# A change to a kernel

A Trainium2 kernel in raw Bass. Each change is traced through the code before it is run; then its result is given, and at the end why.

## The inputs

From the reference program:

~~~python
D_MODEL = 1024
BATCH = 1
SEQ = 512
DEPTH = 2
HEAD_DIM = 64
N_HEADS_A = D_MODEL // (2 * HEAD_DIM)
N_KV_GROUPS = 2
HEADS_PER_GROUP = N_HEADS_A // N_KV_GROUPS
A_WIDTH = N_HEADS_A * HEAD_DIM
KV_WIDTH = N_KV_GROUPS * HEAD_DIM
ROPE_DIM = HEAD_DIM // 4
ROPE_THETA = 500000.0
CMP_BLOCK = 32
CMP_STRIDE = 16
CMP_HIDDEN = 2 * HEAD_DIM
SEL_BLOCK = 64
SEL_TOPK = 16
WINDOW = 512
Q_CHUNK = 128
N_BRANCH = 3
CONV_WIDTH = 3
B_WIDTH = D_MODEL - A_WIDTH
P_IN = A_WIDTH + 6 * KV_WIDTH + N_BRANCH * N_HEADS_A + 3 * B_WIDTH
POOL_WINDOWS = (2, 4, 8, 16)
POOL_GROUP = D_MODEL // len(POOL_WINDOWS)
D_FF = 2816
N_EVEN = (DEPTH + 1) // 2
N_ODD = DEPTH // 2
EPS = 1e-6
NEG = -1e30
kernel_name = 'hybrid_nsa_shortconv_pool_macaron'
_drawn_inputs = setup_inputs
def setup_inputs(seed: int = 0) -> dict:
    key = jax.random.key(seed)
    ks = jax.random.split(key, 20)
    f32 = jnp.float32
    def nrm(k, shape, fan_in):
        return jax.random.normal(k, shape, f32) * (fan_in ** -0.5)
    def gain(k, shape):
        return 1.0 + 0.02 * jax.random.normal(k, shape, f32)
    x = jax.random.normal(ks[0], (BATCH, SEQ, D_MODEL), f32)
    positions = jnp.broadcast_to(jnp.arange(SEQ, dtype=jnp.int32), (BATCH, SEQ))
    return {
        'x': x,
        'positions': positions,
        'ffn_norm': gain(ks[1], (DEPTH, 2, D_MODEL)),
        'ffn_w_gate': nrm(ks[2], (DEPTH, 2, D_MODEL, D_FF), D_MODEL),
        'ffn_w_up': nrm(ks[3], (DEPTH, 2, D_MODEL, D_FF), D_MODEL),
        'ffn_w_down': nrm(ks[4], (DEPTH, 2, D_FF, D_MODEL), D_FF),
        'mix_norm': gain(ks[5], (DEPTH, D_MODEL)),
        'hyb_w_in': nrm(ks[6], (N_EVEN, D_MODEL, P_IN), D_MODEL),
        'hyb_q_norm': gain(ks[7], (N_EVEN, HEAD_DIM)),
        'hyb_k_norm': gain(ks[8], (N_EVEN, N_BRANCH, HEAD_DIM)),
        'hyb_cmp_pos': 0.02 * jax.random.normal(ks[9], (N_EVEN, 2, CMP_BLOCK, HEAD_DIM), f32),
        'hyb_cmp_w1': nrm(ks[10], (N_EVEN, 2, CMP_BLOCK * HEAD_DIM, CMP_HIDDEN), CMP_BLOCK * HEAD_DIM),
        'hyb_cmp_w2': nrm(ks[11], (N_EVEN, 2, CMP_HIDDEN, HEAD_DIM), CMP_HIDDEN),
        'hyb_conv_w': nrm(ks[12], (N_EVEN, CONV_WIDTH, B_WIDTH), CONV_WIDTH),
        'hyb_w_out': nrm(ks[13], (N_EVEN, A_WIDTH + B_WIDTH, D_MODEL), A_WIDTH + B_WIDTH),
        'pool_w': nrm(ks[14], (N_ODD, len(POOL_WINDOWS), POOL_GROUP, POOL_GROUP), POOL_GROUP),
        'pool_scale': 0.5 + 0.05 * jax.random.normal(ks[15], (N_ODD, D_MODEL), f32),
    }
def setup_inputs(seed=0):
    import zlib
    import numpy as np
    out = dict(_drawn_inputs(seed))
    spreads = {}
    factors = {'ffn_norm': 3.444,
     'hyb_q_norm': 8.0,
     'hyb_k_norm': 8.0,
     'hyb_cmp_pos': 8.0,
     'pool_scale': 8.0}
    for name, (base, spread) in spreads.items():
        noise = np.random.default_rng([zlib.crc32(name.encode()), seed]).standard_normal(out[name].shape)
        drawn = base * np.exp(spread * noise) if base else spread * noise
        out[name] = jnp.asarray(drawn.astype(out[name].dtype))
    for name, factor in factors.items():
        out[name] = (out[name] * factor).astype(out[name].dtype)
    return out
~~~

## The kernel

This version passes the check below. Parts that the changes do not touch are left out, as marked.

~~~python
from contextlib import ExitStack
import numpy as np
import concourse.bass as bass
from concourse import mybir
F32 = mybir.dt.float32
F32R = mybir.dt.float32r
BF16 = mybir.dt.bfloat16
I32 = mybir.dt.int32
ALU = mybir.AluOpType
ACT = mybir.ActivationFunctionType
AX_X = mybir.AxisListType.X
P = 128
T = 512
D = 1024
KD = D // P
# ... lines 16 to 18 left out
DH = 64
HEADS = 8
NQ = 4
NC = 31
NCP = 32
# ... lines 24 to 31 left out
FIRST, LAST = 2, KF // 2 - 1
STEPS = LAST - FIRST + 1
FORMS = 7
HALVES = STEPS - 1
TAIL_TILES = KF - 2 * HALVES
H = T // 2
WP = KD * P
# ... lines 39 to 58 left out
def u_last(ffn, d):
    return u_form(ffn, LAST, FORMS + d) + (ffn == 2 and d == KD - 1)
# ... lines 61 to 64 left out
def step_landed_by(ffn, s):
    each = 128 * len(range(FIRST + (s - FIRST) % 2, LAST + 1, 2)) + 32
# ... lines 67 to 73 left out
for ffn in range(4):
# ... lines 75 to 95 left out
STATS = ["x0", "x1", "ks", "kw", "q0", "q1", "q2", "kc", "q3", "x2", "x3", "x4", "x5"]
AUX = ["gains", "rows", "t_vs", "t_vw", "t_gates", "t_hid", "w2", "rot_kc", "t_vc"]
LAST_P = 23
ROTATED = {"ks": (0, 1), "kw": (1, 1), "q0": (0, 2), "q3": (0, 5)}
OUT_PARTS = ((0, 2), (2, 4), (4, 6), (6, 7))
R_FFN, R_MIX, R_PSC, R_CONV, R_QN, R_KN, R_POS, N_ROWS = 0, 32, 48, 56, 68, 69, 72, 104
# ... lines 102 to 132 left out
        for at, many in ((0, w), (N_BAND, counts)):
            c[:, N_CONST + at + BAND_AT[g]:N_CONST + at + BAND_AT[g] + P - 1 + w] = inside / many - (later == 0)
    return c
def circle_parts():
    out, rest = [], 2 * np.pi
    for bits in (9, 20):
        part = np.floor(rest * 2.0 ** bits) / 2.0 ** bits
# ... lines 140 to 148 left out
def build(nc, A, out):
    with ExitStack() as ctx:
        def sb(name, shape, dt=F32, where=ctx):
            return where.enter_context(nc.sbuf_tensor(name, shape, dt))
        def sem(name):
            return ctx.enter_context(nc.semaphore(name))
        consts = sb("consts", [P, N_CONST])
        ident_b = sb("ident_b", [P, P], BF16)
        ones_r = sb("ones_r", [P, P], F32R)
        mask_b = sb("mask_b", [P, P + NQ * NCP], BF16)
        cols = sb("cols", [P, N_ROWS])
        x_t = sb("x_t", [P, KD * T])
# ... lines 161 to 168 stand in the diff
        w_lo = sb("w_lo", [P, 3 * WP], F32R)
        with ExitStack() as at_sums:
            ss_parts = sb("ss_parts", [P, 2, T], F32R, at_sums)
        work = sb("work", [P, 2, T])
        scratch = sb("scratch", [P, 4, T])
        work2, sq, ss, ms = (scratch[:, i, :] for i in range(4))
        rstd = sb("rstd", [P, T])
        cos_t = sb("cos_t", [P, TE])
        sin_t = sb("sin_t", [P, TE])
        w2_raw = sb("w2_raw", [P, 2, 2, DH])
        half = sb("half", [P, 1])
        token = sb("token", [P, 80])
        sums_t, root_t, rstd_t, one_col, eps_q_col = (token[:, a:b] for a, b in ((0, 8), (8, 12), (12, 16), (16, 17), (17, 18)))
        ang, turns, step_ = sin_t[:, 0:T], cos_t[:, 0:T], raw[:, 3, KH2 * P - T:KH2 * P]
        eps_col = sb("eps_col", [P, 1])
        with ExitStack() as once:
            x_in = sb("x_in", [P, NQ, D], F32, once)
            sb("before_rows", [P, 4 * WP], F32, once)
            rows = sb("rows", [N_ROWS, P], F32, once)
            pos_i = sb("pos_i", [P, T], I32, once)
            pos_f = sb("pos_f", [P, T], F32, once)
# ... lines 190 to 196 stand in the diff
                turn_lo = sb("turn_lo", [P, KD * T], F32R, turn_ctx)
            spare = sb("spare", [P, 2 * KD * T], F32, form_ctx)
        with ExitStack() as mix_ctx:
            def mb(name, shape, dt=F32):
                return sb(name, shape, dt, mix_ctx)
# ... lines 202 to 234 left out
        ps_s = ctx.enter_context(nc.psum_tensor("ps_s", [P, 4, T], F32))
        ps_y = ctx.enter_context(nc.psum_tensor("ps_y", [P, 2, T], F32))
        ps_stat = ctx.enter_context(nc.psum_tensor("ps_stat", [P, T], F32))
        ps_aux = ctx.enter_context(nc.psum_tensor("ps_aux", [P, T], F32))
# ... lines 239 to 261 left out
        x_ready = sem("x_ready")
# ... lines 263 to 271 left out
        gate_scaled = sem("gate_scaled")
# ... lines 273 to 277 left out
        aux_done = sem("aux_done")
# ... lines 279 to 341 left out
        t_made = sem("t_made")
        xt_hi_ready = sem("xt_hi_ready")
# ... lines 344 to 359 left out
        part_added = sem("part_added")
# ... lines 361 to 369 left out
        def weight(w, n, first, end):
            return w[:, W_AT[n] + first:W_AT[n] + end]
# ... lines 372 to 390 left out
        def split_shapes(n):
# ... lines 392 to 398 left out
            if n in U_GROUP:
                return mix_at(U_GROUP.index(n)), lambda w: w
            return raw[:, SLOT[n], 0:BLOCKS[n] * P], lambda w: w
        def q_of(ffn, s):
            return STEPS * ffn + s - FIRST
        def turn_at(f):
# ... lines 405 to 421 stand in the diff
        def differences(c):
            return (spare[:, 2 * WP:4 * WP], pair_gu[:, :, :, :].rearrange("p a b c -> p (a b c)"))[c].rearrange(
                "p (t k c) -> p t k c", t=4, k=2)
        def tile_of(tensor, d):
            return tensor[:, bass.ds(d * T, T)]
        turned_banks = [ps_y[:, 0, :], ps_y[:, 1, :], ps_stat[:, :], ps_s[:, 3, :], ps_s[:, 1, :], ps_aux[:, :],
                        ps_y[:, 0, :], ps_y[:, 1, :]]
        squared_tokens = [work[:, 0, :], work[:, 1, :], *(scratch[:, i, :] for i in range(4)), rstd[:, :], cos_t[:, 0:T]]
# ... lines 430 to 439 left out
        def f32(ap):
            return ap.bitcast(F32)
# ... lines 442 to 458 left out
        def _(sp):
# ... lines 460 to 509 left out
            def load_last(ffn, half):
                sp.wait_ge(lo_ready, u_form(ffn, LAST - 1 + half, 6) + 1)
                w = A["ffn_w_down"][ffn // 2, ffn % 2][:, half * 4 * P:(half + 1) * 4 * P]
                each = TAIL_TILES // 2
# ... lines 514 to 590 left out
            for first, end in OUT_PARTS:
                sp.wait_ge(out_copied, end)
                sp.dma_start(out[0, :, first * P:end * P].rearrange("(q p) f -> p q f", p=P),
                             out_rows[:, :, first * P:end * P]).then_inc(out_stored, 16)
            sp.wait_ge(end_copied[1], 1)
            sp.dma_start(out[0, 2 * P:4 * P, D - P:D].rearrange("(q p) f -> p q f", p=P),
                         out_rows[:, 2:4, D - P:D]).then_inc(out_stored, 16)
            sp.wait_ge(out_stored, 16 * (len(OUT_PARTS) + 2))
        @block.tensor
        def _(pe):
            mm = nc.tensor.matmul
            def three(bank, hi, lo, x_hi, x_lo, first, last, **kw):
                mm(bank, hi, x_hi, start=first, stop=False, **kw)
                mm(bank, hi, x_lo, start=False, stop=False, **kw)
                return mm(bank, lo, x_hi, start=False, stop=last, **kw)
            def stat(index, weights, source, cols_=T):
                at_least(pe, ms_ready, index)
                mm(ps_stat[:, 0:cols_], weights, source, start=True, stop=True).then_inc(stat_done, 1)
            def total_stat(version):
# ... lines 610 to 612 left out
                mm(ps_stat[:, :], ones_r[:, :], ss_parts[:, 1, :], start=False, stop=True).then_inc(stat_done, 1)
            def high_first(bank, n, tiles, x_hi, x_lo, k0, first):
                pe.wait_ge(hi_ready, n + 1)
                for k in tiles:
                    hi = weight(w_hi, n, k * P, (k + 1) * P)
# ... lines 618 to 620 left out
                for k in tiles:
                    mm(bank, weight(w_lo, n, k * P, (k + 1) * P), tile_of(x_hi, k0 + k), start=False, stop=False)
            def first_unit():
                for place, k in enumerate(FIRST_ORDER):
                    if place == 2:
                        turn_x(NQ - 1, range(4, KD - 1))
                        for q in range(NQ):
                            turn_x(q, (KD - 1,))
                    hi, lo = (weight(w, 0, k * P, (k + 1) * P) for w in (w_hi, w_lo))
# ... lines 630 to 643 stand in the diff
                    if midway and k == midway[0]:
                        midway[1]()
# ... lines 646 to 652 stand in the diff
                for u in range(4):
                    n, f = U_FFN[ffn] + 4 * i + u, 2 * i + u // 2
                    at_least(pe, up_scaled if u % 2 else gate_scaled, 4 * ffn + f - 1)
                    fresh = peeled and u == 0
                    if peeled and version == 0:
# ... lines 658 to 660 left out
                        if u >= 2:
                            pe.wait_ge(x_ready, COPY_ORDER.index(4 if u == 2 else 3) + 1)
                    if peeled and version == 5 and u < 2:
                        if u == 0:
# ... lines 665 to 671 stand in the diff
                            spread_rstd()
                            turn_rows()
            def first_pair(n):
# ... lines 675 to 682 stand in the diff
                        block_of(m, k)
                for m in range(2):
                    for k in range(KD // 2, KD):
                        if m == 0:
                            pe.wait_ge(xg_lo_ready, KD * XG_OF[5] + k + 1)
                        last_mm = block_of(m, k)
                    last_mm.then_inc(unit_done, 1)
            def spread_rstd():
                pe.wait_ge(const_landed, 16)
                pe.wait_ge(diag_ready, 1)
                for q in range(NQ):
                    last_mm = mm(ps_stat[:, q * P:(q + 1) * P], ones, work2[:, q * P:(q + 1) * P], start=True, stop=True)
                last_mm.then_inc(stat_done, 1)
            def turn_rows():
                pe.wait_ge(rows_landed, 16 * 8)
                pe.wait_ge(x_ready, COPY_ORDER.index(5) + 1)
                nc.tensor.transpose(ps_aux[:, 0:N_ROWS], rows[:, :], ident[0:N_ROWS, 0:N_ROWS]).then_inc(aux_done, 1)
            def leave(d):
                pe.wait_ge(x_ready, KD * 6 + d + 1)
                at_least(pe, out_copied, d - 3)
                for q in range(NQ):
                    t = nc.tensor.transpose(ps_s[:, d % 4, q * P:(q + 1) * P], x_t[:, d * T + q * P:d * T + (q + 1) * P],
                                            ident)
                t.then_inc(out_turned, 1)
            def leave_last():
                for h in range(2):
                    pe.wait_ge(x_ready, KD * 7 + h)
                    pe.wait_ge(out_copied, 4 + h)
                    for q in range(2):
                        at = (KD - 1) * T + (2 * h + q) * P
                        t = nc.tensor.transpose(ps_s[:, 3 - 3 * h, q * P:(q + 1) * P], x_t[:, at:at + P], ident)
# ... lines 714 to 720 stand in the diff
                return mm(bank, token_lo, w_h, start=False, stop=k == 1)
            def mix_group(g):
                pe.wait_ge(lo_ready, U_GROUP[g] + 1)
                pe.wait_ge(xg_lo_ready, KD * XG_OF[4] + 2 * g + 2)
                for b in range(NQ):
                    for k in range(2):
                        last_mm = mix(g, b, k)
                last_mm.then_inc(unit_done, 1)
# ... lines 729 to 735 stand in the diff
                    pe.wait_ge(last_folded, q)
                elif m == 1:
# ... lines 738 to 749 left out
                    pe.wait_ge(xt_lo_ready, 2 * ffn + 2)
                pe.wait_ge(lo_ready, n + 1)
# ... lines 752 to 764 stand in the diff
                r, c = h // 2, ffn
                if r == 0:
# ... lines 767 to 769 left out
                for i in range(2):
                    n = u_half(ffn, h, i)
                    if h:
                        pe.wait_ge(part_added, 4 * HALVES * c + 4 * (h - 1) + 2 * i + 2)
                    pe.wait_ge(lo_ready, n + 1)
                    for e in range(2):
                        for k in range(4):
                            at, f = (2 * k + e) * P, turn_at(4 * r + k)
                            last_mm = three(half_bank(2 * i + e), weight(w_hi, n, at, at + P), weight(w_lo, n, at, at + P),
                                            turn_hi[:, f:f + T], turn_lo[:, f:f + T], k == 0, k == 3)
                    last_mm.then_inc(unit_done, 1)
            def last_round(ffn, version_out):
                c = ffn
                def blocks(d, tiles):
# ... lines 784 to 802 stand in the diff
                        leave(KD - 3)
                        leave(KD - 2)
# ... lines 805 to 808 left out
                    if ffn == 3:
                        leave(d - 2)
# ... lines 811 to 823 left out
            nc.tensor.transpose(ps_aux[:, 0:R_MIX], rows[0:R_MIX, :], ident[0:R_MIX, 0:R_MIX]).then_inc(aux_done, 1)
            def turn_x(q, tiles):
                pe.wait_ge(x_landed[NQ * (tiles[0] // 4) + q], 16)
                for d in tiles:
                    if d == 5 and q == 0:
                        pe.wait_ge(aux_free, 1)
                    if d >= 6 and q == 0:
                        pe.wait_ge(x_ready, COPY_ORDER.index(d - 6) + 1)
# ... lines 832 to 842 left out
            def aux_start(name, i=0):
                pe.wait_ge(aux_free, AUX.index(name) + i)
# ... lines 845 to 854 left out
            def gates():
                pe.wait_ge(proj_scaled, 3)
                pe.wait_ge(gate_w_ready, 1)
                for k in range(KD):
                    group = slice(k % 4 * 32, k % 4 * 32 + 32)
                    last_mm = mm(ps_s[group, 2, :], gate_w[:, k, :], tile_of(x_t, k), start=k < 4, stop=k >= 4)
                last_mm.then_inc(gates_done, 1)
            def turn_gates():
                aux_start("t_gates")
                pe.wait_ge(proj_scaled, 7)
                for q in range(NQ):
                    last_mm = mm(ps_aux[:, q * 24:(q + 1) * 24], vt[:, q * P:(q + 1) * P], select, start=True, stop=True)
                last_mm.then_inc(aux_done, 1)
            def compress():
# ... lines 869 to 872 left out
                for h in range(2):
                    for k in range(KD):
                        for c in range(2):
                            at = c * 2 * T + (h * KD + k) * 2 * NCP
                            last_mm = mm(ps_s[c * DH:(c + 1) * DH, 3, 0:P], qf[:, at:at + 2 * NCP], w1_raw[:, c, h, k * P:(k + 1) * P],
# ... lines 878 to 896 left out
            def project_four(b, i, extra=None, fresh=False):
                for u in range(4):
                    project(U_LOOP + 4 * b + u, i, 8 + 4 * b + u,
                            midway=(5, lambda: head_stat("q3" if b else "q0", sq[:, :], i)) if u == 1 else
# ... lines 901 to 1029 left out
            def from_attention(d):
                n = U_OUT + d
                for k in range(4):
                    last_mm = three(ps_s[:, 2 + d % 2, :], weight(w_hi, n, k * P, (k + 1) * P),
# ... lines 1034 to 1047 left out
            def token_sums():
                pe.wait_ge(token_total, 1)
                for b in range(NQ):
                    last_mm = mm(ps_aux[:, b:b + 1], ss[:, b * P:(b + 1) * P], one_col, start=True, stop=True)
                last_mm.then_inc(stat_done, 1)
            def band_product(d):
                g, bank = d // 2, band_banks[d]
# ... lines 1055 to 1062 left out
                for b in range(NQ):
                    cols_ = band(g, b)
                    last_mm = mm(bank[:, b * P:b * P + cols_.shape[1]], z_t[:, b, d * P:(d + 1) * P], cols_, start=b == 0,
# ... lines 1066 to 1092 left out
        def _(act):
            def copy(dst, src):
                return nc.scalar.copy(dst, src)
            def split(n, i=0):
                n += 4 * i
                at_least(act, unit_done, n - 2)
                if n in FORM_OF:
                    ffn, s, m = FORM_OF[n]
                    if m in MADE_AS and s == FIRST:
                        act.wait_ge(s_made, 4 * ffn + MADE_AS[m])
                    elif m in MADE_AS:
                        act.wait_ge(s_summed[s % 2], summed_by(ffn, s, MADE_AS[m]))
                    else:
                        act.wait_ge(step_landed[(s - FIRST) % 2], step_landed_by(ffn, s))
                elif n in HALF_OF:
                    act.wait_ge(half_landed, half_landed_by(*HALF_OF[n][:2]))
                elif n in LAST_OF:
                    ffn, d = LAST_OF[n]
                    act.wait_ge(step_landed[(LAST - 1 + d // 4 - FIRST) % 2], last_landed_by(ffn, d))
                elif n in U_GROUP:
                    act.wait_ge(mix_landed, 16 * 4)
                else:
                    act.wait_ge(raw_landed[SLOT[n]], landed_by(n))
                source, shaped = split_shapes(n)
                copy(shaped(weight(w_hi, n, 0, BLOCKS[n] * P)), source).then_inc(hi_ready, 1)
            def negate(ffn, s):
                act.wait_ge(step_landed[(s - FIRST) % 2], step_landed_by(ffn, s))
                a21 = quarter_row(s, 1, 0)
                nc.scalar.activation(a21, a21, ACT.Copy, scale=-1.0).then_inc(negated, 1)
                act.wait_ge(lo_ready, u_form(ffn, s - 1, 3) + 1)
                if s - 1 == FIRST:
                    act.wait_ge(s_made, 4 * ffn + 3)
# ... lines 1125 to 1138 stand in the diff
                act.wait_ge(ss_step, KD * (version + 1))
                copy(ss_parts[:, 0, :], ss[:, :]).then_inc(ss_hi_ready, 1)
            def root(name, width, cols_=T, i=0):
                index = STATS.index(name) + i
                act.wait_ge(stat_done, index + 1)
                at_least(act, root_ready, index)
                query = name[0] == "q"
                nc.scalar.activation(ms[:, 0:cols_], ps_stat[:, 0:cols_], ACT.Sqrt, scale=1.0 if query else 1.0 / width,
                                     bias=eps_q_col if query else eps_col[:, :]).then_inc(ms_ready, 1)
            def scale_x(ffn, c, gain):
                x = x_t[:, :].rearrange("p (h k c) -> p h k c", h=2, k=4)
                for h in range(2):
                    for k in range(2):
                        at = gain + 4 * h + 2 * c + k
                        last = nc.scalar.activation(scaled_x(c)[:, h, k, :], x[:, h, 2 * c + k, :], ACT.Copy,
                                                    scale=cols[:, at:at + 1])
# ... lines 1155 to 1161 stand in the diff
                    act.wait_ge(gate_scaled, f + u + 1)
                    nc.scalar.activation(work[:, u % 2, :], work[:, u % 2, :], ACT.Silu).then_inc(silu_ready, 1)
                def high(u):
                    act.wait_ge(a_ready, f + u + 1)
                    copy(tile_of(turn_hi, u), work[:, u % 2, :]).then_inc(act_hi_ready, 1)
# ... lines 1167 to 1204 left out
            def last_high(ffn):
                act.wait_ge(a_ready, 4 * ffn + 4)
                copy(tile_of(turn_hi, 3), work[:, 1, :]).then_inc(act_hi_ready, 1)
# ... lines 1208 to 1210 left out
            def pair_high(ffn, s):
                at = turn_at(2 * s)
                act.wait_ge(pair_product, q_of(ffn, s) + 1)
                copy(turn_hi[:, at:at + 2 * T], work[:, :, :].rearrange("p a t -> p (a t)")).then_inc(turn_hi_ready, 1)
            def snapshot(ffn, s, m):
# ... lines 1216 to 1218 left out
                copy(kept(m), form_banks(m).rearrange("p j (l c) -> p j l c", l=2)).then_inc(snapped, 1)
            def step(ffn, s):
# ... lines 1221 to 1240 left out
                    split(n + 10)
                if ffn == 0 and s == LAST - 2:
# ... lines 1243 to 1250 stand in the diff
                        split(u_last(ffn, d) + 3)
                    if ffn < 3:
                        take_x(version_out, d, gain, d % 2)
            def square_tokens(h, q):
                act.wait_ge(x_landed[NQ * h + q], 16)
                at = NQ * h + q
                nc.scalar.activation(squared_tokens[at], x_in[:, q, h * T:(h + 1) * T], ACT.Square,
                                     accum_out=sums_t[:, at:at + 1]).then_inc(token_sq, 1)
            def first_high(d):
                if d == 0:
# ... lines 1261 to 1267 stand in the diff
                    square_tokens(1, q)
                act.wait_ge(ss_step, KD)
                nc.scalar.activation(root_t, root_t, ACT.Sqrt, scale=1.0 / D, bias=eps_col[:, :]).then_inc(ms_ready, 1)
            def run_ffn(ffn, version, version_out, gain):
# ... lines 1272 to 1297 left out
            def rope_tables():
                act.wait_ge(const_landed, 16)
                copy(ones_r[:, :], ones)
                copy(ident_b[:, :], ident).then_inc(consts_cast, 1)
                copy(mask_b[:, :], consts[:, C_MASK:C_CMASK + NQ * NCP]).then_inc(consts_cast, 1)
# ... lines 1303 to 1410 left out
            def exps(j, s):
# ... lines 1412 to 1415 left out
                for g in range(2):
                    last = nc.scalar.activation(prob_of(s)[:, g * T:g * T + width], ps_s[:, 2 * (s % 2) + g, 0:width],
# ... lines 1418 to 1426 left out
            def take_probs(j, s):
# ... lines 1428 to 1431 left out
                copy(turned(pair % 2)[:, 0, 0:c + 1, c % 2, :],
                     ps_y[:, 0, 0:(c + 1) * P].rearrange("p (k q) -> p k q", q=P)).then_inc(pt_by_act, 1)
            def split_output(j, half_of):
                act.wait_ge(pv_done, 4 * j + half_of + 3)
                at = j * T + half_of * 2 * P
                copy(o_hi[:, at:at + 2 * P], ps_aux[:, half_of * 2 * P:(half_of + 1) * 2 * P]).then_inc(o_hi_ready, 1)
# ... lines 1438 to 1462 left out
            for d in range(KD):
                split(U_OUT + d + 2)
                take_x(2, d, R_FFN + 8)
            run_ffn(1, 2, 3, R_FFN + 16)
            run_ffn(2, 3, 4, R_MIX + KD)
            def scale_tokens(half, b):
                nc.scalar.activation(z_t[:, b, half * T:(half + 1) * T], z_banks[half][b], ACT.Copy,
# ... lines 1470 to 1476 stand in the diff
            nc.scalar.preload_act_table(ACT.Sqrt)
            split(U_GROUP[2])
            split(U_GROUP[3])
# ... lines 1480 to 1486 stand in the diff
            for b in (0, 2):
                scale_tokens(0, b)
# ... lines 1489 to 1497 left out
            copy(out_rows[:, 0:2, D - P:D], ps_s[:, 3, 0:2 * P].rearrange("p (q f) -> p q f", q=2)).then_inc(end_copied[0], 1)
            act.wait_ge(end_copied[0], 1)
            act.dma_start(out[0, 0:2 * P, D - P:D].rearrange("(q p) f -> p q f", p=P),
                          out_rows[:, 0:2, D - P:D]).then_inc(out_stored, 16)
        @block.vector
        def _(dve):
            tt = nc.vector.tensor_tensor
            stt = nc.vector.scalar_tensor_tensor
# ... lines 1506 to 1511 left out
            def split(n, i=0):
                n += 4 * i
                dve.wait_ge(hi_ready, n + 1)
                source, shaped = split_shapes(n)
                tt(shaped(weight(w_lo, n, 0, BLOCKS[n] * P)), source, shaped(f32(weight(w_hi, n, 0, BLOCKS[n] * P))),
                   ALU.subtract).then_inc(lo_ready, 1)
# ... lines 1518 to 1520 left out
            def invert(name, dst, cols_=T, i=0):
                if name[0] != "x":
                    at_least(dve, gained, head_tiles(name) - 1 + i)
                dve.wait_ge(ms_ready, STATS.index(name) + i + 1)
# ... lines 1525 to 1531 stand in the diff
                nc.vector.tensor_copy(out_rows[:, :, d * P:(d + 1) * P],
                                      ps_s[:, d % 4, :].rearrange("p (q f) -> p q f", q=NQ)).then_inc(out_copied, 1)
            def x_forms(ffn, c):
# ... lines 1535 to 1538 left out
                x, t = scaled_x(c), differences(c)
                b11, b12, b21, b22 = x[:, 0, :, H:T], x[:, 0, :, 0:H], x[:, 1, :, H:T], x[:, 1, :, 0:H]
                tt(t[:, 0, :, :], b11, b12, ALU.subtract).then_inc(t_step, 1)
                tt(t[:, 2, :, :], b22, b12, ALU.subtract)
                dve.wait_ge(t_step, 2 * i + 1)
                stt(t[:, 1, :, :], t[:, 0, :, :], -1.0, b22, ALU.mult, ALU.subtract).then_inc(t_step, 1)
                dve.wait_ge(t_step, 2 * i + 2)
# ... lines 1546 to 1552 stand in the diff
                dve.wait_ge(lo_ready, U_FFN[ffn] + 8)
                stt(s1, quarter_row(FIRST, 1, 0), -1.0, quarter_row(FIRST, 1, 1), ALU.mult, ALU.subtract).then_inc(s_made, 1)
            def sum_3(ffn):
# ... lines 1556 to 1558 left out
            def sum_2(ffn):
# ... lines 1560 to 1562 left out
                tt(a11, a11, s1, ALU.add).then_inc(s_made, 1)
            def sum_4(ffn):
# ... lines 1565 to 1567 left out
                tt(a12, a12, quarter_row(FIRST, 0, 0), ALU.add).then_inc(s_made, 1)
            def first_pairs(ffn, version):
                n, f = U_FFN[ffn], 4 * ffn
                def gate_of(u):
                    dve.wait_ge(unit_done, n + 2 * u + 1)
                    dve.wait_ge(root_ready, STATS.index(f"x{version}") + 1)
                    tt(work[:, u % 2, :], ps_s[:, u % 2, :], rstd[:, :], ALU.mult).then_inc(gate_scaled, 1)
                def up_of(u):
                    dve.wait_ge(unit_done, n + 2 * u + 2)
                    if u:
                        dve.wait_ge(a_ready, f + u)
                    tt(work2[:, :], plain_bank(u, 1), rstd[:, :], ALU.mult).then_inc(up_scaled, 1)
                def product_of(u):
                    a = work[:, u % 2, :]
# ... lines 1582 to 1584 left out
                def low_of(u):
                    dve.wait_ge(act_hi_ready, f + u + 1)
                    tt(tile_of(turn_lo, u), work[:, u % 2, :], f32(tile_of(turn_hi, u)), ALU.subtract).then_inc(act_lo_ready, 1)
                if version == 0:
# ... lines 1589 to 1591 left out
                    x_forms(ffn, 0)
                    dve.wait_ge(stat_done, 1)
                    nc.vector.tensor_copy(rstd[:, :], ps_stat[:, :]).then_inc(root_ready, 1)
                    gate_of(0)
                    up_of(0)
                    split(n + 4)
                    x_forms(ffn, 1)
                    split(n + 5)
                elif version == 5:
                    sum_squares()
                    split(n + 3)
                    sums_low(version)
                    split(n + 4)
                    invert("x5", rstd[:, :])
# ... lines 1606 to 1610 left out
                else:
# ... lines 1612 to 1616 left out
                    invert(f"x{version}", rstd[:, :])
                    split(n + 4)
                    gate_of(0)
                    up_of(0)
                    split(n + 5)
                product_of(0)
                if ffn == 0:
                    positions()
                    angles()
                if ffn in (0, 3):
                    split(n + 6)
                    gate_of(1)
                    x_forms_low(ffn, 0)
                    up_of(1)
                    low_of(0)
# ... lines 1632 to 1702 left out
            def product(q):
# ... lines 1704 to 1706 left out
                tt(work[:, :, :], pair_gu[:, 0, :, :], pair_gu[:, 1, :, :], ALU.mult).then_inc(pair_product, 1)
            def pair_low(ffn, s):
                at = turn_at(2 * s)
# ... lines 1710 to 1712 left out
            def add_half(ffn, h, i):
                before = 4 * HALVES * ffn + KD * (h // 2 - 1) + h % 2 * 4 + 2 * i
                dve.wait_ge(unit_done, u_half(ffn, h, i) + 1)
                if h > 1:
                    dve.wait_ge(part_added, before + 2)
                for e in range(2):
                    x = tile_of(x_t, h % 2 * 4 + 2 * i + e)
                    stt(x, half_bank(2 * i + e), 0.5, x, ALU.mult, ALU.add).then_inc(part_added, 1)
            def step(ffn, s):
# ... lines 1722 to 1730 left out
                tt(c11, c11, rstd_of(H, 2), ALU.mult).then_inc(pair_scaled, 1)
# ... lines 1732 to 1741 left out
                left = pair_gu[:, :, :, 0:H]
                tt(left, left, rstd_of(0, 2, 2), ALU.mult).then_inc(pair_scaled, 1)
                scale_last(ffn, s)
                if s < LAST:
                    product(q)
                    add_half(ffn, s - FIRST, 0)
# ... lines 1748 to 1755 stand in the diff
                    if ffn == 3 and d == KD - 1:
                        leave(KD - 3)
                        leave(KD - 2)
# ... lines 1759 to 1761 left out
                    if ffn < 3:
                        xg_low(version_out, d, gain)
                    elif 1 < d < KD - 1:
                        leave(d - 2)
            def add_last(ffn, d):
                dve.wait_ge(unit_done, u_last(ffn, d) + 1)
                dve.wait_ge(part_added, 4 * HALVES * (ffn + 1) - KD + d + 1)
                parts = 2 if ffn == 3 and d == KD - 1 else 1
# ... lines 1770 to 1776 stand in the diff
                                      ps_s[:, 0, 0:2 * P].rearrange("p (q f) -> p q f", q=2)).then_inc(end_copied[1], 1)
            def copy_x(d):
                dve.wait_ge(x_turned, d + 1)
# ... lines 1780 to 1786 stand in the diff
                    copy_x(d)
                dve.wait_ge(token_sq, 2 * NQ)
                tt(root_t, sums_t[:, 0:NQ], sums_t[:, NQ:2 * NQ], ALU.add).then_inc(ss_step, KD)
# ... lines 1790 to 1792 left out
                for q in range(NQ):
                    last = ts(work2[:, q * P:(q + 1) * P], ident, rstd_t[:, q:q + 1], None, ALU.mult)
                last.then_inc(diag_ready, 1)
            def positions():
                dve.wait_ge(aux_done, AUX.index("rows") + 1)
                nc.vector.tensor_copy(cols[:, R_MIX:N_ROWS], ps_aux[:, R_MIX:N_ROWS]).then_inc(aux_free, 1)
            def angles():
                dve.wait_ge(const_landed, 16)
                dve.wait_ge(pos_landed, 16)
                nc.vector.tensor_copy(pos_f[:, :], pos_i[:, :]).then_inc(pos_ready, 1)
                dve.wait_ge(pos_ready, 1)
                ts(ang, pos_f[:, :], freq, None, ALU.mult).then_inc(angle_ready, 1)
                dve.wait_ge(angle_ready, 1)
            def sum_squares():
# ... lines 1807 to 1810 left out
                tt(ss[:, :], sq_tiles[:, 0, :], sq_tiles[:, 1, :], ALU.add).then_inc(ss_step, KD)
# ... lines 1812 to 1820 left out
            dve.wait_ge(aux_done, 1)
            nc.vector.tensor_copy(cols[:, 0:R_MIX], ps_aux[:, 0:R_MIX]).then_inc(aux_free, 1)
# ... lines 1823 to 1832 left out
            def scaled(n, p, dst, src_rows=slice(0, P), i=0):
                dve.wait_ge(unit_done, n + 1 + 4 * i)
                bank = ps_y[:, 0, :] if p == LAST_P else ps_s[:, p % 4, :]
# ... lines 1836 to 2231 left out
~~~

## The check

Each version is built for the chip and then run in the instruction-level simulator with its race detector on. The run must end, and the outputs must be finite and agree with the reference within bounds. A version can fail by a data race, a semaphore race, a deadlock, NaN or inf, wrong values, a read of memory that it has not written, or a refusal by the build. The simulator fills memory that was never written with NaN and refuses most reads of bytes that still belong to an earlier tile.

## Change 1, to the kernel above

~~~diff
--- before.py
+++ after.py
@@ -161,8 +161,7 @@
         with ExitStack() as before_output:
             xg = sb("xg", [P, 2 * KD * T], F32R, before_output)
         out_rows = sb("out_rows", [P, NQ, D])
-        behind_output = sb("behind_output", [P, KD * T])
-        out_flat = out_rows[:, :, :].rearrange("p q d -> p (q d)")
+        sb("behind_output", [P, KD * T])
         xg_hi, xg_lo = xg[:, 0:KD * T], xg[:, KD * T:2 * KD * T]
         raw = sb("raw", [P, 4, KH2 * P])
         w_hi = sb("w_hi", [P, 3 * WP], F32R)
@@ -190,7 +189,6 @@
         with ExitStack() as form_ctx:
             raw_b = sb("raw_b", [P, 4 * WP], F32, form_ctx)
             xt = sb("xt", [P, 2 * 4 * 4 * H], F32R, form_ctx)
-            xt_hi, xt_lo = xt[:, 0:4 * 4 * H], xt[:, 4 * 4 * H:2 * 4 * 4 * H]
             pair_gu = sb("pair_gu", [P, 2, 2, T], F32, form_ctx)
             with ExitStack() as turn_ctx:
                 turn_hi = sb("turn_hi", [P, KD * T], F32R, turn_ctx)
@@ -405,17 +403,28 @@
             return f % KD * T
         def half_bank(d):
             return (ps_y[:, 0, :], ps_y[:, 1, :], ps_stat[:, :], ps_aux[:, :])[d % 4]
-        def quarters_of_x(tensor):
-            return tensor[:, :].rearrange("p (t k c) -> p t k c", t=4, k=4)
         def parts_of(ap):
             return ap[:, :].rearrange("p (l c) -> p l c", l=2)
         def form_banks(m):
             return ps_s[:, 2:4, :] if m in (1, 3, 5) else ps_s[:, 0:2, :]
         def plain_bank(f, up):
-            return ps_y[:, f % 2, :] if up and f >= 2 else ps_s[:, 2 * up + f % 2, :]
+            if f >= 2:
+                return ps_y[:, f - 2, :] if up else (ps_stat[:, :], ps_aux[:, :])[f - 2]
+            return ps_s[:, 2 * up + f, :]
+        def last_bank(d):
+            return ps_aux[:, :] if d == 2 else ps_y[:, d % 2, :]
         def kept(m):
-            rows = behind_output[:, 0:4 * T] if m == 2 else out_flat[:, 0:4 * T]
-            return rows.rearrange("p (j l c) -> p j l c", j=2, l=2)[:, :, :, 0:H]
+            rows = out_rows[:, :, :].rearrange("p q d -> p (q d)").rearrange("p (k h l c) -> p k h l c", k=4, h=2, l=2)
+            return rows[:, 2:4, 0, :, :] if m == 2 else rows[:, 0:2, 0, :, :]
+        FLAT = 1
+        def x_tile(part, d, version=0):
+            if version == FLAT:
+                return tile_of((xg_hi, xg_lo)[part], d)
+            return xg[:, bass.ds(d * 2 * T, 2 * T)].rearrange("p (h l c) -> p h l c", h=2, l=2)[:, :, part, :]
+        def like(version, ap):
+            return ap if version == FLAT else parts_of(ap)
+        def quarters_of_x(part):
+            return xt[:, :].rearrange("p (t k l c) -> p t k l c", t=4, k=4, l=2)[:, :, :, part, :]
         def scaled_x(c):
             return (pair_gu[:, :, :, :].rearrange("p a b c -> p (a b c)"), spare[:, 6 * WP:8 * WP])[c].rearrange(
                 "p (h k c) -> p h k c", h=2, k=2)
@@ -630,14 +639,14 @@
                     pe.wait_ge(xg_hi_ready, place + 1)
                     if place == 0:
                         pe.wait_ge(hi_ready, 1)
-                    mm(ps_s[:, 0, :], hi, tile_of(xg_hi, k), start=place == 0, stop=False)
+                    mm(parts_of(ps_s[:, 0, :]), hi, x_tile(0, k), start=place == 0, stop=False)
                     pe.wait_ge(xg_lo_ready, place + 1)
-                    mm(ps_s[:, 0, :], hi, tile_of(xg_lo, k), start=False, stop=False)
+                    mm(parts_of(ps_s[:, 0, :]), hi, x_tile(1, k), start=False, stop=False)
                     if place == 0:
                         pe.wait_ge(lo_ready, 1)
-                    last_mm = mm(ps_s[:, 0, :], lo, tile_of(xg_hi, k), start=False, stop=place == KD - 1)
+                    last_mm = mm(parts_of(ps_s[:, 0, :]), lo, x_tile(0, k), start=False, stop=place == KD - 1)
                 last_mm.then_inc(unit_done, 1)
-            def unit(n, i, bank, x_hi, x_lo, k0=0, first=True, last=True, version=None, midway=None):
+            def unit(n, i, bank, x_hi, x_lo, k0=0, first=True, last=True, version=None, midway=None, of_tile=tile_of):
                 n += 4 * i
                 pe.wait_ge(lo_ready, n + 1)
                 for k in range(BLOCKS[n]):
@@ -646,7 +655,7 @@
                     if version is not None:
                         pe.wait_ge(xg_lo_ready, KD * XG_OF[version] + k + 1)
                     last_mm = three(bank, weight(w_hi, n, k * P, (k + 1) * P), weight(w_lo, n, k * P, (k + 1) * P),
-                                    tile_of(x_hi, k0 + k), tile_of(x_lo, k0 + k),
+                                    of_tile(x_hi, k0 + k), of_tile(x_lo, k0 + k),
                                     first and k == 0, last and k == BLOCKS[n] - 1)
                 last_mm.then_inc(unit_done, 1)
             def up(ffn, version, i, peeled):
@@ -665,7 +674,7 @@
                             first_pair(n)
                         continue
                     stat_unit, stat_place = (2, 6) if version == 5 else (1, 4)
-                    unit(n, 0, plain_bank(f, u % 2), xg_hi, xg_lo, version=version if fresh else None,
+                    unit(n, 0, parts_of(plain_bank(f, u % 2)), 0, 1, version=version if fresh else None, of_tile=x_tile,
                          midway=(stat_place, lambda: total_stat(version)) if peeled and u == stat_unit and version else None)
                     if peeled and version == 0:
                         if u == 2:
@@ -675,8 +684,8 @@
                 pe.wait_ge(lo_ready, n + 2)
                 pe.wait_ge(x_ready, KD * 5 + 2)
                 def block_of(m, k):
-                    return three(ps_s[:, 2 * m, :], weight(w_hi, n + m, k * P, (k + 1) * P),
-                                 weight(w_lo, n + m, k * P, (k + 1) * P), tile_of(xg_hi, k), tile_of(xg_lo, k), k == 0, k == KD - 1)
+                    return three(parts_of(ps_s[:, 2 * m, :]), weight(w_hi, n + m, k * P, (k + 1) * P),
+                                 weight(w_lo, n + m, k * P, (k + 1) * P), x_tile(0, k), x_tile(1, k), k == 0, k == KD - 1)
                 for k in range(KD // 2):
                     pe.wait_ge(xg_lo_ready, KD * XG_OF[5] + k + 1)
                     for m in range(2):
@@ -714,7 +723,7 @@
                     t.then_inc(end_turned, 1)
             def mix(g, b, k):
                 n, bank = U_GROUP[g], z_banks[g // 2][b][:, g % 2 * 2 * P:(g % 2 + 1) * 2 * P]
-                token_hi, token_lo = (x[:, (2 * g + k) * T + b * P:(2 * g + k) * T + (b + 1) * P] for x in (xg_hi, xg_lo))
+                token_hi, token_lo = (x_tile(part, 2 * g + k)[:, b // 2, b % 2 * P:(b % 2 + 1) * P] for part in range(2))
                 w_h, w_l = (weight(w, n, k * 2 * P, (k + 1) * 2 * P) for w in (w_hi, w_lo))
                 mm(bank, token_hi, w_h, start=k == 0, stop=False)
                 mm(bank, token_hi, w_l, start=False, stop=False)
@@ -729,7 +738,7 @@
             def form(ffn, s, m):
                 q, n = q_of(ffn, s), u_form(ffn, s, m)
                 if m == 0 and s == FIRST:
-                    pe.wait_ge(gate_scaled, 4 * ffn + 4)
+                    pe.wait_ge(gate_scaled, 4 * ffn + 2)
                 elif m == 1 and s == FIRST:
                     pe.wait_ge(up_scaled, 4 * ffn + 2)
                 elif m == 0:
@@ -752,13 +761,13 @@
                 for j in range(2):
                     bank = form_banks(m)[:, j, :]
                     for k in range(4):
-                        x_at = (k + 4 * (m > 0)) * T + (0 if m == 5 else H)
-                        t_at = ({2: 1, 4: 2, 6: 3}.get(m, 0) * 4 + k) * H
-                        x_both = parts_of(xg)[:, :, x_at:x_at + H] if m in (0, 1, 5) else parts_of(xt)[:, :, t_at:t_at + H]
+                        x_at = 2 * T * (k + 4 * (m > 0)) + (0 if m == 5 else T)
+                        t_at = ({2: 1, 4: 2, 6: 3}.get(m, 0) * 4 + k) * T
+                        x_both = xg[:, x_at:x_at + T] if m in (0, 1, 5) else xt[:, t_at:t_at + T]
                         at = (4 * j + k) * P
-                        mm(parts_of(bank), weight(w_hi, n, at, at + P), x_both, start=m in (0, 1, 3) and k == 0, stop=False,
+                        mm(bank, weight(w_hi, n, at, at + P), x_both, start=m in (0, 1, 3) and k == 0, stop=False,
                            skip_group_check=True)
-                        last_mm = mm(bank[:, H:T], weight(w_lo, n, at, at + P), x_both[:, 0, :], start=False, stop=k == 3,
+                        last_mm = mm(bank[:, H:T], weight(w_lo, n, at, at + P), x_both[:, 0:H], start=False, stop=k == 3,
                                      skip_group_check=True)
                 last_mm.then_inc(unit_done, 1)
             def half_round(ffn, h):
@@ -784,19 +793,21 @@
                     n = u_last(ffn, d)
                     for k in tiles:
                         f = turn_at(2 * HALVES + k)
-                        last_mm = three(ps_y[:, d % 2, :], weight(w_hi, n, k * P, (k + 1) * P), weight(w_lo, n, k * P, (k + 1) * P),
+                        last_mm = three(last_bank(d), weight(w_hi, n, k * P, (k + 1) * P), weight(w_lo, n, k * P, (k + 1) * P),
                                         turn_hi[:, f:f + T], turn_lo[:, f:f + T], k == 0, k == TAIL_TILES - 1)
                     return last_mm
                 pe.wait_ge(turn_lo_ready, q_of(ffn, LAST))
-                for d in range(2):
-                    pe.wait_ge(part_added, 4 * HALVES * (c + 1) - 2)
+                for d in range(3):
+                    pe.wait_ge(part_added, 4 * HALVES * (c + 1) - (2 if d < 2 else 0))
                     pe.wait_ge(lo_ready, u_last(ffn, d) + 1)
                     blocks(d, range(TAIL_TILES - 2))
                 pe.wait_ge(turn_lo_ready, q_of(ffn, LAST) + 1)
-                for d in range(2):
+                for d in range(3):
                     blocks(d, range(TAIL_TILES - 2, TAIL_TILES)).then_inc(unit_done, 1)
-                for d in range(2, KD):
-                    pe.wait_ge(x_ready, KD * version_out + d - 1)
+                    if ffn == 3 and d == 2:
+                        leave(0)
+                for d in range(3, KD):
+                    pe.wait_ge(x_ready, KD * version_out + d - (1 if d > 4 else 2))
                     pe.wait_ge(lo_ready, u_last(ffn, d) + 1)
                     if ffn == 3 and d == KD - 1:
                         blocks(d, range(TAIL_TILES // 2))
@@ -1125,14 +1136,14 @@
                 else:
                     act.wait_ge(s_summed[(s - 1) % 2], summed_by(ffn, s - 1, 3))
                 nc.scalar.activation(s1, quarter_row(s, 1, 1), ACT.Copy, scale=-1.0).then_inc(negated, 1)
-            def xg_high(d, gain):
-                nc.scalar.activation(tile_of(xg_hi, d), tile_of(x_t, d), ACT.Copy,
+            def xg_high(version, d, gain):
+                nc.scalar.activation(x_tile(0, d, version), like(version, tile_of(x_t, d)), ACT.Copy,
                                      scale=cols[:, bass.ds(gain + d, 1)]).then_inc(xg_hi_ready, 1)
             def take_x(version, d, gain, odd=None):
                 at_least(act, ss_step, KD * version + d - 1)
                 act.wait_ge(x_ready, KD * version + d + 1)
                 if gain is not None:
-                    xg_high(d, gain)
+                    xg_high(version, d, gain)
                 nc.scalar.activation(square_of(d % 2 if odd is None else odd), tile_of(x_t, d),
                                      ACT.Square).then_inc(sq_ready, 1)
             def sums_high(version):
@@ -1155,7 +1166,7 @@
                 last.then_inc(x_scaled, 1)
             def x_forms_high(ffn, c):
                 act.wait_ge(t_made, 2 * ffn + c + 1)
-                copy(quarters_of_x(xt_hi)[:, :, 2 * c:2 * c + 2, :], differences(c)).then_inc(xt_hi_ready, 1)
+                copy(quarters_of_x(0)[:, :, 2 * c:2 * c + 2, :], differences(c)).then_inc(xt_hi_ready, 1)
             def first_pairs(ffn):
                 n, f = U_FFN[ffn], 4 * ffn
                 def silu(u):
@@ -1243,8 +1254,8 @@
                     rope_tables()
                     nc.scalar.preload_act_table(ACT.Silu)
             def last_round(ffn, version_out, gain):
+                split(u_last(ffn, 2))
                 pair_of_silu(q_of(ffn, LAST))
-                split(u_last(ffn, 2))
                 pair_high(ffn, LAST)
                 for d in range(KD if ffn != 2 else KD - 2):
                     if d < KD - 1 and u_last(ffn, d) + 3 < U_END:
@@ -1261,7 +1272,7 @@
                     act.wait_ge(x_ready, 1)
                 else:
                     act.wait_ge(x_turned, d + 1)
-                nc.scalar.activation(tile_of(xg_hi, d), turned_banks[d] if d else tile_of(x_t, 0), ACT.Copy,
+                nc.scalar.activation(x_tile(0, d), parts_of(turned_banks[d] if d else tile_of(x_t, 0)), ACT.Copy,
                                      scale=cols[:, R_FFN + d:R_FFN + d + 1]).then_inc(xg_hi_ready, 1)
             def first_root():
                 for q in range(1, NQ):
@@ -1470,7 +1481,7 @@
                                      scale=rstd_t[:, b:b + 1]).then_inc(z_by_act, 1)
             def pooled(d):
                 act.wait_ge(x_ready, KD * 5 + d + 1)
-                xg_high(d, R_FFN + 24)
+                xg_high(5, d, R_FFN + 24)
                 nc.scalar.activation(sq_tiles[:, d, :], tile_of(x_t, d), ACT.Square).then_inc(sq_ready, 1)
             split(U_GROUP[1])
             take_x(4, KD - 2, R_MIX + KD)
@@ -1480,7 +1491,7 @@
             act.wait_ge(ss_step, KD * 4 + KD - 2)
             act.wait_ge(x_ready, KD * 4 + KD)
             nc.scalar.activation(square_of(KD - 1), tile_of(x_t, KD - 1), ACT.Square).then_inc(sq_ready, 1)
-            xg_high(KD - 1, R_MIX + KD)
+            xg_high(4, KD - 1, R_MIX + KD)
             act.wait_ge(stat_done, STATS.index("x4") + 1)
             nc.scalar.activation(root_t, ps_aux[:, 0:NQ], ACT.Sqrt, scale=1.0 / D, bias=eps_col[:, :]).then_inc(ms_ready, 1)
             act.wait_ge(root_ready, STATS.index("x4") + 1)
@@ -1525,7 +1536,7 @@
                 nc.vector.reciprocal(dst, ms[:, 0:cols_]).then_inc(root_ready, 1)
             def xg_low(version, d, gain):
                 dve.wait_ge(xg_hi_ready, KD * XG_OF[version] + d + 1)
-                stt(tile_of(xg_lo, d), tile_of(x_t, d), cols[:, bass.ds(gain + d, 1)], f32(tile_of(xg_hi, d)),
+                stt(x_tile(1, d, version), like(version, tile_of(x_t, d)), cols[:, bass.ds(gain + d, 1)], f32(x_tile(0, d, version)),
                     ALU.mult, ALU.subtract).then_inc(xg_lo_ready, 1)
             def leave(d):
                 dve.wait_ge(out_turned, d + 1)
@@ -1546,7 +1557,7 @@
                 tt(t[:, 3, :, :], b21, t[:, 1, :, :], ALU.add).then_inc(t_made, 1)
             def x_forms_low(ffn, c):
                 dve.wait_ge(xt_hi_ready, 2 * ffn + c + 1)
-                tt(quarters_of_x(xt_lo)[:, :, 2 * c:2 * c + 2, :], differences(c), f32(quarters_of_x(xt_hi)[:, :, 2 * c:2 * c + 2, :]),
+                tt(quarters_of_x(1)[:, :, 2 * c:2 * c + 2, :], differences(c), f32(quarters_of_x(0)[:, :, 2 * c:2 * c + 2, :]),
                    ALU.subtract).then_inc(xt_lo_ready, 1)
             def sum_1(ffn):
                 dve.wait_ge(step_landed[0], step_landed_by(ffn, FIRST))
@@ -1748,8 +1759,8 @@
                     pair_low(ffn, s)
                     split(n + 10)
             def last_round(ffn, version_out, gain):
+                split(u_last(ffn, 2))
                 product(q_of(ffn, LAST))
-                split(u_last(ffn, 2))
                 pair_low(ffn, LAST)
                 for d in range(KD if ffn != 2 else KD - 2):
                     n = u_last(ffn, d)
@@ -1770,7 +1781,7 @@
                 for h in range(parts):
                     each = T // parts
                     x = x_t[:, d * T + h * each:d * T + (h + 1) * each]
-                    stt(x, ps_y[:, d % 2, h * each:(h + 1) * each], 0.5, x, ALU.mult, ALU.add).then_inc(x_ready, 1)
+                    stt(x, last_bank(d)[:, h * each:(h + 1) * each], 0.5, x, ALU.mult, ALU.add).then_inc(x_ready, 1)
             def end_low():
                 dve.wait_ge(end_turned, 2)
                 nc.vector.tensor_copy(out_rows[:, 2:4, D - P:D],
@@ -1780,7 +1791,7 @@
                 nc.vector.tensor_copy(tile_of(x_t, d), turned_banks[d]).then_inc(x_ready, 1)
             def first_low(d):
                 dve.wait_ge(xg_hi_ready, FIRST_ORDER.index(d) + 1)
-                stt(tile_of(xg_lo, d), turned_banks[d] if d else tile_of(x_t, 0), cols[:, R_FFN + d:R_FFN + d + 1], f32(tile_of(xg_hi, d)),
+                stt(x_tile(1, d), parts_of(turned_banks[d] if d else tile_of(x_t, 0)), cols[:, R_FFN + d:R_FFN + d + 1], f32(x_tile(0, d)),
                     ALU.mult, ALU.subtract).then_inc(xg_lo_ready, 1)
             def first_rstd():
                 for d in COPY_ORDER[2:]:
~~~

### Trace

**Step 1. The diff, hunk by hunk.**
- 161: drops the names `behind_output` and `out_flat`; the bytes stay allocated.
- 189: drops `xt_hi` and `xt_lo`.
- 405: `plain_bank` moves gates 2 and 3 to `ps_stat` and `ps_aux`. New `last_bank`, `kept`, `x_tile`, `like` and `quarters_of_x`.
- 630, 646, 665, 675: gate and up matmuls read `x_tile` and write `parts_of(bank)`.
- 714: `mix` slices `x_tile` per token block.
- 729: form 0 of the first step waits for `gate_scaled` 4·ffn+2 instead of +4.
- 752: forms read contiguous hi|lo runs of `xg` and `xt`.
- 784: the last round opens with three columns, waits on `part_added` and `x_ready` change, and `leave(0)` moves.
- 1125, 1155, 1261, 1470, 1480: ACT writers use the new layout; `xg_high` takes a version.
- 1243, 1748: `split(u_last(ffn, 2))` moves ahead of the LAST pair's silu and product.
- 1525, 1546, 1770, 1780: DVE low parts use the new layout; `add_last` reads `last_bank(d)`.

**Step 2. Does the `xg` layout agree between writer and reader?** Tile d occupies elements 1024d to 1024d+1023 as (h, l, c) with c = 256. `x_tile(0, d)` is `[P, 2, 256]` with step 512. `parts_of` gives a bank or an `x_t` tile the same `[P, 2, 256]` shape. Form 0 with k=3 reads 3072+512 to 4095, which is tile 3, h=1, hi then lo. Form 5 with k=0 reads 4096 to 4607, tile 4, h=0. The old code read offsets H and 0 of the same tiles, so the values agree. Version 1 goes to `tile_of((xg_hi, xg_lo)[part], d)`, which suits the flat projections. Versions 2 to 5 are interleaved for both ACT and DVE.

**Step 3. `xt` and `mix`.** `xt` is (t, k, l, c) and holds 4·4·2·256 = 8192 elements. The last form read starts at 15·512 = 7680 and ends at 8192, inside the tensor. `mix` with b=3 takes h=1, columns 128 to 255, which are tokens 384 to 511. Both are right.

**Step 4. Does `kept` hit live x data?** `out_rows` covers the first 4096 elements of `xg`, tiles 0 to 3. `rows[:, 0:2, 0]` is tiles 0 and 1, h=0. `rows[:, 2:4, 0]` is tiles 2 and 3, h=0. Forms read only h=1 of tiles 0 to 3, so the two snapshots use dead bytes and do not overlap each other.

**Step 5. The gate banks.** PE now writes gate f=2 to `ps_stat` and f=3 to `ps_aux`. The DVE reader printed in `first_pairs` is unchanged: `tt(work[:, u % 2, :], ps_s[:, u % 2, :], rstd[:, :], ALU.mult).then_inc(gate_scaled, 1)`. If `gate_of(2)` and `gate_of(3)` are called, they read `ps_s` 0 and 1, which hold gates 0 and 1. Those calls would be in lines left out. Form 0 writes `ps_s[:, 0:2, :]` after only `gate_scaled` 4·ffn+2, and the two up units before it need no more than that value from the gates. A `gate_of(3)` reading `ps_s[:, 1, :]` is therefore not ordered by this wait against the form. This is a serious mismatch in its own right; its certainty depends on the unseen calls.

**Step 6. Is early reuse of `ps_stat` and `ps_aux` safe in ffn 0?** Gate 2 waits for `gate_scaled` 1, and `gate_of(0)` follows the DVE copy out of `ps_stat`. Gate 3 waits for 2, and `gate_of(1)` follows `positions()`, which reads `ps_aux`. Both reuses are ordered.

**Step 7. The last round's banks, run by hand.** `last_bank` gives: d=0 y0, d=1 y1, d=2 aux, d=3 y1, d=4 y0, d=5 y1, d=6 y0, d=7 y1. Tile d's addition raises `x_ready` to KD·v+d+1, as `act.wait_ge(x_ready, KD * version + d + 1)` confirms. For ffn 0, v=1: tile 0 gives 9 and tile 1 gives 10.
- d=2: aux needs `half_bank(3)` drained; the wait for `part_added` 4·HALVES·(c+1) with nothing subtracted covers it.
- d=3: the wait is 8+3−2 = 9, tile 0 only. The bank is y1, whose earlier content is column 1, and `add_last(0, 1)` raises the count to 10.
- d=4: the wait is 10, and bank y0 was drained at 9. Safe.
- d=5: the wait is 12, tile 3 added, bank y1. Safe.
- d=7: the wait is 14, tile 5 added, bank y1. Safe.

Only d=3 falls short. The old code waited for KD·v+2 there.

**Step 8. Does another wait close d=3?** PE also waits for `lo_ready` of `u_last(ffn, 3)`. ACT splits that unit in its iteration d=0 (`split(u_last(ffn, d) + 3)`). The DVE order around `add_last` is in three lines left out, but the prologue split stops at column 2, so the matching place for column 3 is iteration d=0, before `add_last(ffn, 1)`. ACT's split asks only for `unit_done` of n−2, which is column 0 finished. `leave(0)` in ffn 3 waits for tile 0 only. No printed edge makes the `start` matmul into `ps_y[:, 1, :]` follow the DVE read `stt(x, last_bank(d)[...], 0.5, x, ...)` of column 1. The PSUM page of the Trainium skill says that a TensorE write and a VectorE read of one bank and quadrant must be kept apart by a semaphore, whatever the addresses. Here the same addresses are overwritten.

**Step 9. Could the moved splits deadlock?** ACT's `split(u_last(ffn, 2))` needs `unit_done` up to `u_last(ffn, 0)`, all units before the last round. Those need pairs only through LAST−1, not the LAST product. PE then waits for `turn_lo_ready`, which DVE reaches after its split. `leave(0)` waits for tile 0's addition, and its three columns are already issued. No cycle is seen.

**Step 10. Weighing.** The new layouts are consistent. Column 3 of the first last round overwrites `ps_y[:, 1, :]` with only tile 0's addition waited for, in all four ffns. The gate reader left at `ps_s` would give a race with form 0 even earlier, and wrong values if something unseen ordered it. Both point first to unordered PSUM accesses that the race detector should report before any comparison of outputs. The forecast is a data race, with wrong values as the alternative.

Verdict before the run: it fails with a data race (chance of passing: 3 in 100).

### Result

The version failed with a data race.

~~~text
RaceCondition: Single-core race (core 0)
WRITE(xt) without proper synchronization with prior op READ(rows) which is PE instruction #110, but this WRITE is only synchronized with PE instructions through #81.
Prior Instruction I-849 :  PE Matmult wait:S[x_ready]>=6 out=[dt.float32@ps_aux_set:[[512, 128], [1, 104]]] in=[dt.float32@consts_set:[[794, 104], [1, 104]], dt.float32@rows_set:[[128, 104], [1, 128]]] start_tensor_calc=True stop_tensor_calc=True is_transpose=True tile_size=(128, 128) tile_position=(0, 0)  update:S[aux_done]++1
Current Instruction I-10314 : ACT TensorCopy wait:S[t_made]>=1 out=[dt.float32r@xt_set:[[8192, 128], [2048, 4], [512, 2], [1, 256]]] in=[dt.float32@spare_set+2048:[[8192, 128], [1, 2048]]]  update:S[xt_hi_ready]++1
~~~

## Trying a fix

ACT's first `x_forms_high` writes `xt` while PE #110, the transpose in `turn_rows`, may still read `rows`. `rows` shares bytes with `xt` elements 4096-4223, and `pos_i` and `pos_f` follow to 5247. Old high parts stayed below 4096. The new `quarters_of_x` steps 2048 per t, so t=2 starts on `rows`. `t_made` comes from `x_forms`, before `positions` and `angles`.

A wait on `angle_ready` would likely deadlock: #81 ends the second unit, so ACT has not yet run `split(n + 5)`, which DVE needs first. Moving the three inputs under early `turn_lo` works, since DVE writes it after `angles`.

Steps 5, 7 and 8 name two further unordered PSUM uses: `gate_of` must read `plain_bank(u, 0)`, and column 3 must await tile 1.

~~~diff
--- before.py
+++ after.py
@@ -183,5 +183,5 @@
         with ExitStack() as once:
             x_in = sb("x_in", [P, NQ, D], F32, once)
-            sb("before_rows", [P, 4 * WP], F32, once)
+            sb("before_rows", [P, 14 * WP], F32, once)
             rows = sb("rows", [N_ROWS, P], F32, once)
             pos_i = sb("pos_i", [P, T], I32, once)
@@ -808,5 +808,5 @@
                         leave(0)
                 for d in range(3, KD):
-                    pe.wait_ge(x_ready, KD * version_out + d - (1 if d > 4 else 2))
+                    pe.wait_ge(x_ready, KD * version_out + d - (2 if d == 4 else 1))
                     pe.wait_ge(lo_ready, u_last(ffn, d) + 1)
                     if ffn == 3 and d == KD - 1:
@@ -1583,5 +1583,5 @@
                     dve.wait_ge(unit_done, n + 2 * u + 1)
                     dve.wait_ge(root_ready, STATS.index(f"x{version}") + 1)
-                    tt(work[:, u % 2, :], ps_s[:, u % 2, :], rstd[:, :], ALU.mult).then_inc(gate_scaled, 1)
+                    tt(work[:, u % 2, :], plain_bank(u, 0), rstd[:, :], ALU.mult).then_inc(gate_scaled, 1)
                 def up_of(u):
                     dve.wait_ge(unit_done, n + 2 * u + 2)
~~~

`rows` to `pos_f` now span elements 18432 to 19583 from the start of `raw_b`, inside `turn_lo` tiles 0 to 2 and clear of `differences(0)` and `scaled_x(1)`. `form_ctx` already reaches 22528, so the space total does not grow. `low_of(0)` follows `angles` on DVE. Gates 2 and 3 are read where PE puts them, and column 3 waits for tile 1. Unseen users of `spare`, `ps_stat` or `ps_aux` remain the main risk. Chance of passing: 73 in 100.

The patched version passed the check.

The run confirms the three edits together; none was tested alone, and the patched version was not run on a chip. Moving `rows`, `pos_i` and `pos_f` cures the fault without a new wait and keeps the interleaved layout. It now rests on no write through `turn_lo` or `spare` reaching those bytes before their last use as inputs; the run reported none, though left-out lines are not printed. The `gate_of` edit rests on left-out calls for gates 2 and 3, and the `angle_ready` deadlock was not tried.

## Why change 1 failed

Tensors that share bytes need an order from every old access to each new writer of those bytes; the message and the allocation code give the rule. Before the change only DVE's low half reached `rows`, after `positions()`, which waits for `aux_done`. A chip can be harmed (not run): the overview page of the Trainium skill calls unsynchronised concurrent access a real hazard, and the transpose could read overwritten `rows`.

The trace in hindsight. Right outcome by a wrong cause: the trace blamed PSUM bank reuse, while the message names `xt` over `rows`. Step 3 is where it was missed. It checked only the extent: "inside the tensor". Step 10's "The new layouts are consistent" overlooks the shared bytes, and the pair that the message reports is not one of the PSUM pairs it expected. Step 5's stale gate bank (calls left out) and steps 7 and 8's missing tile 1 addition at d=3 are likely real, not run alone. The patched version has neither: it uses `plain_bank(u, 0)` and waits for KD·v+2 at d=3. Step 8 guessed at left-out DVE lines.

To carry over. When a tensor's internal layout changes, map each writer's new ranges onto every earlier tensor that shares those bytes, and find the wait or explicit drain that puts that tensor's accesses first.
